# A change to a kernel

A Trainium2 kernel in raw Bass. Each change is traced through the code before it is run; then its result is given, and at the end why.

## The inputs

From the reference program:

~~~python
D_MODEL = 1024
BATCH = 1
SEQ = 1024
DEPTH = 1
GRID_W = 64
CTX_LEN = 256
HEAD_DIM = 64
N_Q_HEADS = 12
N_KV_HEADS = 4
Q_PER_KV = N_Q_HEADS // N_KV_HEADS
ATTN_WIDTH = N_Q_HEADS * HEAD_DIM
KV_WIDTH = N_KV_HEADS * HEAD_DIM
N_FOURIER_GROUPS = 4
FOURIER_GROUP_DIM = 64
FOURIER_WIDTH = N_FOURIER_GROUPS * FOURIER_GROUP_DIM
MIX_WIDTH = FOURIER_WIDTH + ATTN_WIDTH
IN_WIDTH = FOURIER_WIDTH + ATTN_WIDTH + 2 * KV_WIDTH
Q_BLOCK = 128
ROPE_BASE = 10000.0
N_EXPERTS = 16
EC_CAPACITY_FACTOR = 2
D_EXPERT = 2048
N_MOD = 6
NORM_EPS = 1e-6
kernel_name = "hymba_fnet_gqa_ec_moe_dit"
_drawn_inputs = setup_inputs
def setup_inputs(seed: int = 0) -> dict:
    key = jax.random.key(seed)
    ks = jax.random.split(key, 20)
    f32 = jnp.float32
    nrm = lambda k, shp, s: jax.random.normal(k, shp, f32) * s
    return {
        "x": nrm(ks[0], (BATCH, SEQ, D_MODEL), 1.0),
        "c": nrm(ks[1], (BATCH, D_MODEL), 1.0),
        "ctx": nrm(ks[2], (BATCH, CTX_LEN, D_MODEL), 1.0),
        "c_ctx": nrm(ks[3], (D_MODEL,), 1.0),
        "w_mod": nrm(ks[4], (DEPTH, D_MODEL, N_MOD * D_MODEL), 0.5 * D_MODEL ** -0.5),
        "b_mod": nrm(ks[5], (DEPTH, N_MOD * D_MODEL), 0.02),
        "norm_mix_g": 1.0 + nrm(ks[6], (DEPTH, D_MODEL), 0.1),
        "norm_ffn_g": 1.0 + nrm(ks[7], (DEPTH, D_MODEL), 0.1),
        "w_in": nrm(ks[8], (DEPTH, D_MODEL, IN_WIDTH), D_MODEL ** -0.5),
        "w_four": nrm(ks[9], (DEPTH, N_FOURIER_GROUPS, FOURIER_GROUP_DIM, FOURIER_GROUP_DIM), FOURIER_GROUP_DIM ** -0.5),
        "q_norm_g": 1.0 + nrm(ks[10], (DEPTH, HEAD_DIM), 0.1),
        "k_norm_g": 1.0 + nrm(ks[11], (DEPTH, HEAD_DIM), 0.1),
        "w_out": nrm(ks[12], (DEPTH, MIX_WIDTH, D_MODEL), MIX_WIDTH ** -0.5),
        "w_router": nrm(ks[13], (DEPTH, D_MODEL, N_EXPERTS), D_MODEL ** -0.5),
        "w_gate": nrm(ks[14], (DEPTH, N_EXPERTS, D_MODEL, D_EXPERT), D_MODEL ** -0.5),
        "w_up": nrm(ks[15], (DEPTH, N_EXPERTS, D_MODEL, D_EXPERT), D_MODEL ** -0.5),
        "w_down": nrm(ks[16], (DEPTH, N_EXPERTS, D_EXPERT, D_MODEL), D_EXPERT ** -0.5),
        "final_norm_g": 1.0 + nrm(ks[17], (D_MODEL,), 0.1),
    }
def setup_inputs(seed=0):
    import zlib
    import numpy as np
    out = dict(_drawn_inputs(seed))
    spreads = {}
    factors = {'ctx': 8.0,
     'c_ctx': 3.504,
     'b_mod': 4.156,
     'norm_mix_g': 4.409,
     'norm_ffn_g': 3.05,
     'q_norm_g': 8.0,
     'k_norm_g': 8.0}
    for name, (base, spread) in spreads.items():
        noise = np.random.default_rng([zlib.crc32(name.encode()), seed]).standard_normal(out[name].shape)
        drawn = base * np.exp(spread * noise) if base else spread * noise
        out[name] = __import__('jax').numpy.asarray(drawn.astype(out[name].dtype))
    for name, factor in factors.items():
        out[name] = (out[name] * factor).astype(out[name].dtype)
    return out
~~~

## The kernel

This version passes the check below. Parts that the changes do not touch are left out, as marked.

~~~python
from contextlib import ExitStack
import numpy as np
import concourse.bass as bass
from concourse import mybir
P = 128
D = 1024
N = 1024
L = 256
HD = 64
NQ, NKV = 12, 4
REP = NQ // NKV
FG, FD = 4, 64
FW = FG * FD
QW, KW = NQ * HD, NKV * HD
IN = FW + QW + 2 * KW
QK = QW + KW
# ... lines 17 to 23 left out
KD = D // P
TL, TC = N // P, L // P
TS = TL + TC
KEYS = N + L
HALF = N // 2 + 1
UC = 512
UM = 256
# ... lines 31 to 39 left out
def constants():
    n, m = np.arange(N)[:, None], np.arange(HALF)[None, :]
    turn = 2 * np.pi * ((n * m) % N) / N
# ... lines 43 to 45 left out
    two = np.eye(P // FD)
# ... lines 47 to 54 left out
    rope = np.stack([cos, sin]).astype(np.float32)
    return {"dft": dft, "chan": chan, "rope": rope}
def build(nc, a, out):
    ctx = ExitStack()
    def dram(name, shape, dt):
        return nc.dram_tensor(name, shape, dt, kind="Internal").ap()
    def sem(name):
        return ctx.enter_context(nc.semaphore(name))
    def sb(name, shape, dt=F32, where=ctx):
        return where.enter_context(nc.sbuf_tensor(name, shape, dt))
    x_d = a["x"].rearrange("b (t p) d -> (b t) p d", p=P)
    ctx_d = a["ctx"].rearrange("b (t p) d -> (b t) p d", p=P)
    out_d = out.rearrange("b (t p) d -> (b t) p d", p=P)
    w_mod = a["w_mod"][0].rearrange("(k p) n -> p k n", p=P)
    w_in = a["w_in"][0].rearrange("(k p) n -> p k n", p=P)
# ... lines 70 to 72 left out
    def row(v):
        return v.partition_broadcast(P)
    q_d = dram("q_scratch", [TL, P, NQ * 2 * P], F32)
    h2_d = dram("h2_scratch", [N, D], F32)
    acc_d = dram("acc_scratch", [N, D], F32)
    with ctx:
        psum = ctx.enter_context(nc.psum_tensor("banks", [P, 8, 512], F32))
        ident = sb("ident", [P, P])
        ones = sb("ones", [P, P])
        rows = sb("rows", [P, 4, D])
        G1, SH2, SC2, G2 = range(4)
        aff = sb("aff", [E, N])
        eps_c = sb("eps_c", [P, 2])
        K = ExitStack()
        ks = sb("ks", [P, NKV, KEYS], F32R, K)
        vs = sb("vs", [P, TS, NKV, 2, HD], F32R, K)
        f_tok = sb("f_tok", [P, TL, FW], F32, K)
        y_t = sb("y_t", [P, 2, N], F32, K)
        A = ExitStack()
        unit = [sb(f"unit{i}", [P, KD, UM], F32, A) for i in range(2)]
        win = sb("win", [P, KD, IN], F32, A)
        vec = sb("vec", [5 * KD, P], F32, A)
        c_sig = sb("c_sig", [P, KD, 2], F32, A)
        bg_col = sb("bg_col", [P, 3 * KD], F32, A)
        bm_col, g_col = bg_col[:, 0:2 * KD], bg_col[:, 2 * KD:3 * KD]
        mod_col = sb("mod_col", [P, 2, 2, KD], F32, A)
        xt = sb("xt", [P, D], F32, A)
        xn = sb("xn", [P, D], F32, A)
        junk = sb("junk", [P, D], mybir.dt.bfloat16, A)
        ht = [sb(f"ht{i}", [P, KD, P], F32, A) for i in range(2)]
        stat = sb("stat", [P, 4], F32, A)
        prj = sb("prj", [P, IN], F32, A)
        g_qk = sb("g_qk", [P, 2, HD], F32, A)
        rope = sb("rope", [P, 2, TL, HD], F32, A)
        sq = sb("sq", [P, QK], F32, A)
# ... lines 108 to 150 stand in the diff
            def _(sp):
                for r, v in ((0, a["c"].rearrange("b (k p) -> (b k) p", p=P)), (KD, a["c_ctx"].rearrange("(k p) -> k p", p=P)),
# ... lines 153 to 191 stand in the diff
                pool.memset(ones[:, :], 1.0)
                pool.memset(eps_c[:, 0:1], -0.5)
                pool.memset(eps_c[:, 1:2], EPS * D)
                pool.wait_ge(s["pool_order"], 1)
                pool.affine_select(out=ident[:, :], in_=ident[:, :], compare_op=ALU.not_equal, fill=1.0,
                                   base=0, pattern=[[-1, P]], channel_multiplier=1).then_inc(s["ident_done"], 1)
# ... lines 198 to 210 stand in the diff
                    after(pool, s["hl_done"], n)
                    pool.tensor_tensor(sq[:, c0:QK], prj[:, FW + c0:FW + QK], prj[:, FW + c0:FW + QK], ALU.mult).then_inc(s["pool_qk"], 1)
                    pool.tensor_copy(vs[:, n, :, 0, :], prj[:, FW + QK:IN].rearrange("p (h d) -> p h d", d=HD)).then_inc(s["pool_v"], 1)
                    if kind == "lat":
                        pool.tensor_copy(f_tok[:, n - TC, :], prj[:, 0:FW]).then_inc(s["f_done"], 1)
                    pool.wait_ge(s["ss16_done"], n + 1)
                    after(pool, s["hl_done"], n)
# ... lines 218 to 233 stand in the diff
                        act.wait_ge(s["cols_done"], 2)
                    j = 1 if kind == "ctx" else 0
                    for k in range(KD // 2):
                        i = act.activation(ht[par][:, k, :], psum[:, XT, k * P:(k + 1) * P], ACT.Identity,
                                           scale=mod_col[:, 0, j, k:k + 1], bias=mod_col[:, 1, j, k:k + 1])
                    i.then_inc(s["hTa"], 1)
                def two(n, par, kind):
                    act.wait_ge(s["proj_done"], n + 1)
                    c0 = 0 if kind == "lat" else FW + QW
                    after(act, s["pool_v"], n)
                    after(act, s["v_done"], n)
                    if not isinstance(n, int) or n > TC:
                        act.wait_ge(s["f_done"], n - TC)
                    pj = psum[:, PJ:PJ + 3, :].rearrange("p a n -> p (a n)")
                    act.activation(prj[:, c0:IN], pj[:, c0:IN], ACT.Copy).then_inc(s["prj_done"], 1)
                def three(n, par, kind):
# ... lines 250 to 267 stand in the diff
                def link(ins):
                    order[0] += 1
                    ins.then_inc(s["dve_order"], 1)
# ... lines 271 to 277 stand in the diff
                    link(dve.tensor_tensor(mod_col[:, 0, j, :], cols[:, 1, j, :], bg_col[:, KD:2 * KD], ALU.add))
                    i = dve.scalar_tensor_tensor(out=mod_col[:, 0, j, :], in0=mod_col[:, 0, j, :], scalar=1.0,
# ... lines 280 to 292 stand in the diff
                    for k in range(KD // 2, KD):
# ... lines 294 to 300 stand in the diff
                    if kind == "ctx":
                        base = first_order + n * CH["ctx"]
                    else:
                        base = first_order + TC * CH["ctx"] + (n - TC) * CH["lat"]
                    count = [0]
                    def chain(ins):
                        count[0] += 1
                        ins.then_inc(s["dve_order"], 1)
                        dve.wait_ge(s["dve_order"], base + count[0])
                    def hv(ap):
                        return ap.rearrange("p (h d) -> p h d", d=HD)
                    dve.wait_ge(s["prj_done"], n + 1)
                    dve.wait_ge(s["pool_v"], n + 1)
                    dve.tensor_tensor(vs[:, n, :, 1, :], hv(prj[:, FW + QK:IN]), vs[:, n, :, 0, :].bitcast(F32), ALU.subtract)
                    if kind == "lat":
                        dve.tensor_tensor(hv(qkn[:, 0:QW]), hv(prj[:, FW:FW + QW]),
                                          g_qk[:, 0, :].unsqueeze(1).broadcast_to([P, NQ, HD]), ALU.mult)
                    dve.tensor_tensor(hv(qkn[:, QW:QK]), hv(prj[:, FW + QW:FW + QK]),
                                      g_qk[:, 1, :].unsqueeze(1).broadcast_to([P, NKV, HD]), ALU.mult).then_inc(s["v_done"], 1)
                    dve.wait_ge(s["pool_qk"], n + 1)
                    dve.tensor_reduce(ss[:, 0, h0:NH], hv(sq[:, c0:QK]), AX, ALU.add).then_inc(s["ss16_done"], 1)
                    dve.wait_ge(s["rstd16_done"], n + 1)
                    chain(dve.tensor_tensor(hv(qkn[:, c0:QK]), hv(qkn[:, c0:QK]),
                                            ss[:, 0, h0:NH].unsqueeze(2).broadcast_to([P, nh, HD]), ALU.mult))
                    v = qkn
                    if kind == "lat":
                        t = n - TC
                        q5 = qkn[:, :].rearrange("p (h g s d) -> p h g s d", g=2, s=2, d=HD // 4)
                        r5 = rot[:, :].rearrange("p (h g s d) -> p h g s d", g=2, s=2, d=HD // 4)
                        for half in range(2):
                            tab = rope[:, 1, t, :].rearrange("p (g s d) -> p g s d", g=2, s=2)[:, :, half, :]
                            i = dve.tensor_tensor(r5[:, :, :, half, :], q5[:, :, :, 1 - half, :],
                                                  tab.unsqueeze(1).broadcast_to([P, NH, 2, HD // 4]), ALU.mult)
                        chain(i)
                        chain(dve.tensor_tensor(hv(qkn[:, :]), hv(qkn[:, :]),
                                                rope[:, 0, t, :].unsqueeze(1).broadcast_to([P, NH, HD]), ALU.mult))
                        chain(dve.tensor_tensor(rot[:, :], rot[:, :], qkn[:, :], ALU.add))
                        v = rot
                    if kind == "ctx":
                        after(dve, s["qkt_done"], n)
                    else:
                        after(dve, s["qkt_done"], (n - TC) * QTG + TC)
                    if kind == "lat":
                        vq = hv(v[:, 0:QW]).unsqueeze(2).broadcast_to([P, NQ, 2, HD])
                        dve.tensor_copy(hlq[:, :, 0, :, :], vq)
                    chain(dve.tensor_copy(hlk[:, :, 0, :], hv(v[:, QW:QK])))
                    if kind == "lat":
                        dve.tensor_tensor(hlq[:, :, 1, :, :], vq, hlq[:, :, 0, :, :].bitcast(F32), ALU.subtract)
# ... lines 349 to 375 stand in the diff
            @block.tensor
            def _(pe):
                pe.wait_ge(s["ident_done"], 1)
                pe.wait_ge(s["small_in"], 16 * 4)
                pe.transpose(psum[:, 6, 0:5 * KD], vec[:, :], ident[0:5 * KD, 0:5 * KD]).then_inc(s["vec_t"], 1)
# ... lines 381 to 393 stand in the diff
                    for k in range(KD):
                        i = pe.transpose(psum[:, XT + k // 4, (k % 4) * P:(k % 4 + 1) * P], xn[:, k * P:(k + 1) * P], ident[:, :])
                        if k % 4 == 3:
                            i.then_inc(s["xT_done"], 1)
# ... lines 398 to 444 stand in the diff
        K.close()
        nc_phase_m(nc, ctx, sem, sb, a, psum, ident, rows, aff, eps_c, h2_d, acc_d, w_gate, w_up, w_down, out_d)
def after(eng, sem_, v):
    if not (isinstance(v, int) and v <= 0):
        eng.wait_ge(sem_, v)
def nc_phase_b(nc, ctx, sem, sb, a, K, psum, ident, ones, rows, aff, eps_c, ks, vs, f_tok, y_t,
               q_d, h2_d, acc_d, x_d):
    G1, SH2, SC2, G2 = range(4)
    F = ExitStack()
    dft = sb("dft", [P, 2, TL, HALF + 1], F32, F)
    chan = sb("chan", [P, 3, P], F32, F)
    wf = sb("wf", [P, 2, P], F32, F)
    ab = sb("ab", [P, 2, 3, P], F32, F)
    gt = sb("gt", [P, 2, 2, HALF + 1], F32, F)
    s = {n: sem("f_" + n) for n in ("wf_zero", "chan_in", "dft_in", "ab_mm", "ab_done", "g_mm", "g_done", "y_mm", "y_done")}
    with nc.Block() as block:
        @block.sync
        def _(sp):
            for i in range(2):
# ... lines 464 to 485 left out
        def _(act):
            for c in range(2):
                for i in range(2):
                    act.wait_ge(s["g_mm"], 2 * c + i + 1)
                    act.activation(gt[:, c, i, 0:HALF - 1], psum[:, 2 * c + i, :], ACT.Copy).then_inc(s["g_done"], 1)
            for c in range(2):
                act.wait_ge(s["y_mm"], 3 * c + 1)
                act.activation(y_t[:, c, 0:HALF - 1], psum[:, 2 * c, :], ACT.Copy).then_inc(s["y_done"], 1)
# ... lines 494 to 541 left out
    s = {n: sem("b_" + n) for n in (
# ... lines 543 to 546 left out
    CH = [(0, 512), (512, 1024), (1024, KEYS)]
# ... lines 548 to 582 left out
    with nc.Block() as block:
        @block.sync
        def _(sp):
            sp.dma_start(wrt[:, :, :], a["w_router"][0].rearrange("(k p) e -> p k e", p=P)).then_inc(s["w_in"], 16)
            wo = a["w_out"][0]
            for g in range(NKV):
                half = (g % 2) * HD
                sp.dma_start(wout[half:half + HD, 3 * (g // 2):3 * (g // 2) + REP, :],
                             wo[FW + g * REP * HD:FW + (g + 1) * REP * HD, :].rearrange("(r p) n -> p r n", p=HD)).then_inc(s["w_in"], 16)
            sp.dma_start(wout[:, 6:8, :], wo[0:FW, :].rearrange("(k p) n -> p k n", p=P)).then_inc(s["w_in"], 16)
            def step(t, prev, cur):
                if cur:
                    after(sp, s["s_done"], t * NS)
                    sp.dma_start(qt[:, :, :, :].rearrange("p h a n -> p (h a n)").bitcast(F32), q_d[t]).then_inc(s["q_in"], 16)
                if prev:
                    after(sp, s["x2_done"], (t - 1) * 2)
                    sp.dma_start(xr[:, :], x_d[t - 1]).then_inc(s["x_in"], 16)
                    sp.wait_ge(s["x2_done"], t * 2)
                    sp.dma_start(acc_d.rearrange("(t p) d -> t p d", p=P)[t - 1], x2[:, :]).then_inc(s["x2_out"], 16)
                    sp.wait_ge(s["h2b"], t)
                    sp.dma_start(h2_d.rearrange("(t p) d -> t p d", p=P)[t - 1], h2[:, :]).then_inc(s["h2_out"], 16)
            schedule(step, sp)
            sp.wait_ge(s["x2_out"], 16 * TL)
            sp.wait_ge(s["h2_out"], 16 * TL)
        @block.gpsimd
        def _(pool):
            def step(t, prev, cur):
                use = use_numbers(prev, cur)
                if prev:
                    after(pool, s["x2_done"], 2 * (t - 1))
                    pool.tensor_copy(mix[:, 6:8, :], y_t[:, :, bass.ds((t - 1) * P, P)]).then_inc(s["ymix_done"], 1)
                for i in range(NQ):
                    if cur:
                        g, r = i // 3, i % 3
                        if r == 0:
                            if f"R{i}" in use:
                                pool.wait_ge(s["misc_mm"], misc(t, use[f"R{i}"]) + 1)
                        pool.wait_ge(s["rden_done"], NQ * t + i + 1)
                        pool.tensor_tensor(diag[g % 2][:, r, :], ident[:, :], rden[:, i:i + 1].broadcast_to([P, P]), ALU.mult).then_inc(s["diag_done"], 1)
                    if prev and i == 6:
                        pool.wait_ge(s["ss_done"], t)
                        pool.tensor_tensor(st2[:, 1:2], st2[:, 0:1], eps_c[:, 1:2], ALU.add).then_inc(s["mean"], 1)
                        pool.wait_ge(s["mean"], t)
                        pool.tensor_tensor(st2[:, 2:3], st2[:, 1:2], eps_c[:, 0:1], ALU.pow).then_inc(s["rstd_done"], 1)
            schedule(step, pool)
        @block.scalar
        def _(act):
            def step(t, prev, cur):
                use = use_numbers(prev, cur)
                fl = flushes(prev, cur)
                for i in range(NQ):
                    if i in fl:
# ... lines 635 to 637 left out
                        if fl[i] % 2 == 0:
                            act.activation(oth[0:HD, :], psum[HD:P, OB, 0:REP * P], ACT.Copy).then_inc(s["oth_done"], 1)
                        else:
                            act.activation(oth[HD:P, :], psum[0:HD, OB, 0:REP * P], ACT.Copy).then_inc(s["oth_done"], 1)
                        act.wait_ge(s["misc_mm"], misc(t, use[f"R{i}"]) + 1)
                        after(act, s["mix_done"], G)
                        act.activation(rbc[:, :], psum[:, MB, 0:REP * P], ACT.Copy).then_inc(s["misc_free"], 1)
                    ex = list(range(NCH)) if cur else []
                    its = items(i, prev, cur)
                    while ex or its:
                        if its:
# ... lines 649 to 653 left out
                            act.activation(pth[:, k % 4, :], psum[:, PTB + k % 2, 0:REP * P], ACT.Copy).then_inc(s["hi_done"], 1)
# ... lines 655 to 665 left out
                    if prev and i == 8:
                        act.wait_ge(s["misc_mm"], misc(t, use["HT0"]) + 1)
                        after(act, s["neg_done"], t - 1)
                        act.activation(h2t[:, 0:4, :].rearrange("p k n -> p (k n)"), psum[:, MB, :], ACT.Copy).then_inc(s["misc_free"], 1)
                    if prev and i == 9:
                        act.wait_ge(s["misc_mm"], misc(t, use["HT1"]) + 1)
                        act.activation(h2t[:, 4:8, :].rearrange("p k n -> p (k n)"), psum[:, MB, :], ACT.Copy).then_inc(s["misc_free"], 1)
# ... lines 673 to 680 left out
                    if prev and i == 11:
                        act.wait_ge(s["misc_mm"], misc(t, use["AF"]) + 1)
                        act.activation(aff[:, bass.ds((t - 1) * P, P)], psum[0:E, MB, 0:P], ACT.Copy).then_inc(s["misc_free"], 1)
            schedule(step, act)
        @block.vector
        def _(dve):
            def step(t, prev, cur):
# ... lines 688 to 690 left out
                base = 0 if isinstance(t, int) and t == 0 else PER0 + (t - 1) * PER
                count = [0]
                def chain(ins):
                    count[0] += 1
                    ins.then_inc(s["dve_order"], 1)
                    dve.wait_ge(s["dve_order"], base + count[0])
                for i in range(NQ):
# ... lines 698 to 705 left out
                    if i in fl:
                        G = 4 * t + fl[i]
                        par = fl[i] % 2
# ... lines 709 to 711 left out
                        dve.tensor_tensor(osum[h, :], psum[h, OB, 0:REP * P], oth[h, :], ALU.add).then_inc(s["osum_done"], 1)
# ... lines 713 to 729 left out
                    if prev and i in (4, 5):
# ... lines 731 to 733 left out
                        if j == 0:
                            dve.wait_ge(s["x_in"], 16 * t)
                            after(dve, s["x2_out"], 16 * (t - 1))
                            after(dve, s["h2a"], t - 1)
                        dve.tensor_tensor(x2[:, c], psum[:, MB, :], rows[:, G1, c], ALU.mult).then_inc(s["misc_free"], 1)
                        dve.wait_ge(s["misc_free"], misc(t, use[f"OP{j}"]) + 1)
                        dve.tensor_tensor(x2[:, c], x2[:, c], xr[:, c], ALU.add).then_inc(s["x2_done"], 1)
                    if prev and i == 6:
# ... lines 742 to 746 left out
                        dve.tensor_tensor(h2[:, :], h2[:, :], rows[:, SH2, :], ALU.add).then_inc(s["h2b"], 1)
# ... lines 748 to 757 left out
        def _(pe):
            pe.wait_ge(s["w_in"], 16 * 6)
            def step(t, prev, cur):
# ... lines 761 to 776 left out
                for i in range(NQ):
                    if cur:
                        for c, (lo, hi) in enumerate(CH):
# ... lines 780 to 784 left out
                            pe.matmul(o, qt[:, i, 1, :], ks[:, i // 3, lo:hi], start=False, stop=True).then_inc(s["s_done"], 1)
# ... lines 786 to 828 left out
                    if prev and i == 11:
                        misc_free("AF")
                        pe.transpose(psum[0:E, MB, 0:P], lg[:, 0, :], ident[:, :]).then_inc(s["misc_mm"], 1)
            schedule(step, pe)
    B.close()
def nc_phase_m(nc, ctx, sem, sb, a, psum, ident, rows, aff, eps_c, h2_d, acc_d, w_gate, w_up, w_down, out_d):
    G1, SH2, SC2, G2 = range(4)
    M = ExitStack()
    NU = 4
    CH = KD * UC // 2
    NJ = DE // UC
    unit = [sb(f"munit{i}", [P, KD * UC], F32, M) for i in range(NU)]
# ... lines 841 to 860 left out
    s = {n: sem("m_" + n) for n in (
# ... lines 862 to 864 left out
    unit_in = [sem(f"munit_in{i}") for i in range(NU)]
    NX = 4
    xa_in = [sem(f"xa_in{i}") for i in range(NX)]
    xa_out = [sem(f"xa_out{i}") for i in range(NX)]
# ... lines 869 to 872 left out
    with nc.Block() as block:
        @block.sync
        def _(sp):
            def load(e, k, src, cols):
                dst = unit[k % NU][:, :].rearrange("p (k n) -> p k n", n=cols)
# ... lines 878 to 883 left out
                sp.dma_start(dst, src).then_inc(unit_in[k % NU], 16)
# ... lines 885 to 904 left out
        def _(pool):
            pool.wait_ge(s["cols_done"], 2)
            pool.memset(carry[:, :], 0.0).then_inc(s["carried"], 1)
            def carrier(n):
                pool.wait_ge(s["carried"], n + 1)
                pool.tensor_tensor(carry[:, 1:2], carry[:, 0:1], carry[:, 0:1], ALU.add).then_inc(s["carried"], 1)
            def gather(e):
                after(pool, s["x_in"], 16 * e)
                pool.tensor_copy(idx_g[:, :], icol[:, bass.ds(e, 1)]).then_inc(s["idx_g"], 1)
# ... lines 914 to 916 left out
                pool.indirect_dma_start(out=xe[:, :], out_offset=None, in_=h2_d,
                                        in_offset=bass.IndirectOffsetOnAxis(ap=idx_g[:, 0:1], axis=0)).then_inc(s["x_in"], 16)
            def scatter(e):
                after(pool, s["y_out"], 16 * e)
                pool.tensor_copy(idx_s[:, :], icol[:, bass.ds(e, 1)])
                pool.tensor_copy(gate_s[:, :], gcol[:, bass.ds(e, 1)]).then_inc(s["sel_done"], 1)
# ... lines 923 to 925 left out
                pool.indirect_dma_start(out=acc_d, out_offset=bass.IndirectOffsetOnAxis(ap=idx_s[:, 0:1], axis=0),
                                        in_=ysc[:, :], in_offset=None, compute_op=ALU.add).then_inc(s["y_out"], 16)
# ... lines 928 to 934 left out
            for t in range(TL):
                pool.wait_ge(s["a_done"], t + 1)
                pool.tensor_tensor(fst[:, t, 1:2], fst[:, t, 0:1], eps_c[:, 1:2], ALU.add).then_inc(s["mean"], 1)
# ... lines 938 to 940 left out
        def _(act):
            def x_part(e, half):
                act.wait_ge(s["x_mm"], 2 * e + half + 1)
                after(act, s["up_mm"], NJ * e)
                act.activation(x_hi[:, 4 * half:4 * half + 4, :].rearrange("p k n -> p (k n)"), psum[:, XB, :], ACT.Copy).then_inc(s["x_a"], 1)
# ... lines 946 to 957 left out
            def turn(e, j):
                st = NJ * e + j
                act.wait_ge(s["ht_mm"], st + 1)
                if not (isinstance(e, int) and e == 0 and j < 2):
                    act.wait_ge(s["down_mm"], st - 1)
                act.activation(hidt[j % 2][:, :, :].rearrange("p k n -> p (k n)"), psum[:, HB, :], ACT.Copy).then_inc(s["ht_done"], 1)
# ... lines 964 to 998 left out
        def _(dve):
# ... lines 1000 to 1010 left out
            dve.tensor_copy(gcol[:, :], psum[:, 0, 0:E]).then_inc(s["cols_done"], 1)
            dve.tensor_copy(icol[:, :], psum[:, 1, 0:E]).then_inc(s["cols_done"], 1)
# ... lines 1013 to 1034 left out
            def expert(e, first, last):
                for j in range(NJ):
                    ahead = j < NJ - 1 or not last
# ... lines 1038 to 1063 left out
        def _(pe):
# ... lines 1065 to 1095 left out
            def turn(e, j):
                st = NJ * e + j
                pe.wait_ge(s["hid_done"], st + 1)
                after(pe, s["ht_done"], st)
                for k in range(4):
                    i = pe.transpose(psum[:, HB, k * P:(k + 1) * P], hid[j % 2][:, k * P:(k + 1) * P], ident[:, :])
                i.then_inc(s["ht_mm"], 1)
# ... lines 1103 to 1154 left out
~~~

## The check

Each version is built for the chip and then run in the instruction-level simulator with its race detector on. The run must end, and the outputs must be finite and agree with the reference within bounds. A version can fail by a data race, a semaphore race, a deadlock, NaN or inf, wrong values, a read of memory that it has not written, or a refusal by the build. The simulator fills memory that was never written with NaN and refuses most reads of bytes that still belong to an earlier tile.

## Change 1, to the kernel above

~~~diff
--- before.py
+++ after.py
@@ -108,43 +108,42 @@
         ss = sb("ss", [P, 4, NH], F32, A)
         qkn = sb("qkn", [P, QK], F32, A)
         rot = sq
-        c_wide = prj[:, 0:KD * P].rearrange("p (k n) -> p k n", n=P)
+        c_wide = xt[:, :].rearrange("p (k n) -> p k n", n=P)
         hlq = sb("hlq", [P, NQ, 2, 2, HD], F32R, A)
         hlk = sb("hlk", [P, NKV, 2, HD], F32R, A)
         qst = sb("qst", [P, NQ, 2, P], F32, A)
+        c_rows = qst[0:2, :, :, :].rearrange("p h a n -> p (h a n)")
+        row_unit = [unit[i][:, :, :] for i in range(2)] + [win[:, :, i * UM:(i + 1) * UM] for i in range(6)]
         s = {n: sem(n) for n in (
-            "ident_done", "f_done", "small_in", "tables_in", "vec_t", "silu_done", "wide_done", "cols_done",
+            "ident_done", "f_done", "small_in", "tables_in", "vec_t", "silu_done", "wide_done", "c_row_done", "c_col_done", "cols_done",
             "win_in", "x_in", "ss_done", "rstd_done", "xn_done", "xT_done", "hTa", "hTb", "proj_done",
             "prj_done", "pool_qk", "ss16_done", "rstd16_done", "hl_done", "pool_v", "v_done", "qkt_done",
             "qkt_act", "qkt_dve", "q_out", "row_mm", "row_done", "unit_used", "norm_row_in",
             "mean_done", "dve_order", "pool_order", "eps_done")}
         unit_in = [sem(f"unit_in{i}") for i in range(2)]
+        row_in = [sem(f"row_in{i}") for i in range(8)]
         NC_UNITS, NR_UNITS = 2 * D // UM, 4 * D // UM
-        def pipeline(eng, one, two, three, early=False):
-            def step(s_, par, first, mid, last):
-                if first:
-                    one(s_ + 1, 1 - par, first)
-                if last and early:
-                    three(s_ - 1, 1 - par, last)
-                if mid:
-                    two(s_, par, mid)
-                if last and not early:
-                    three(s_ - 1, 1 - par, last)
-            step(-1, 1, "ctx", None, None)
-            step(0, 0, "ctx", "ctx", None)
-            step(1, 1, "lat", "ctx", "ctx")
-            step(2, 0, "lat", "lat", "ctx")
-            step(3, 1, "lat", "lat", "lat")
-            step(4, 0, "lat", "lat", "lat")
+        def pipeline(eng, stages):
+            def step(s_, par):
+                for stage, ahead in stages:
+                    n = s_ + ahead
+                    if not isinstance(n, int):
+                        stage(n, (par + ahead) % 2, "lat")
+                    elif 0 <= n < TS:
+                        stage(n, n % 2, "ctx" if n < TC else "lat")
+            for s_ in range(-2, 4):
+                step(s_, s_ % 2)
             with eng.Fori(0, (TS - 6) // 2) as pair:
-                step(2 * pair + 5, 1, "lat", "lat", "lat")
-                step(2 * pair + 6, 0, "lat", "lat", "lat")
-            step(TS - 1, 1, None, "lat", "lat")
-            step(TS, 0, None, None, "lat")
+                step(2 * pair + 4, 0)
+                step(2 * pair + 5, 1)
+            for s_ in range(TS - 2, TS + 2):
+                step(s_, s_ % 2)
         def after(eng, sem_, v):
             if not (isinstance(v, int) and v <= 0):
                 eng.wait_ge(sem_, v)
         XT, PJ, QT = 0, 2, 5
+        ROW_BANKS = (0, 1, 7, 2, 3, 4)
+        EARLY = 5
         QTG = 7
         with nc.Block() as block:
             @block.sync
@@ -153,39 +152,47 @@
                              (2 * KD, a["b_mod"][0][0:2 * D].rearrange("(k p) -> k p", p=P)),
                              (4 * KD, a["norm_mix_g"][0].rearrange("(k p) -> k p", p=P))):
                     sp.dma_start(vec[r:r + v.shape[0], :], v).then_inc(s["small_in"], 16)
+                sp.dma_start(xt[:, :], ctx_d[0]).then_inc(s["x_in"], 16)
                 for u in range(NC_UNITS):
                     if u >= 2:
                         sp.wait_ge(s["unit_used"], u - 1)
                     sp.dma_start(unit[u % 2][:, :, :], w_mod[:, :, u * UM:(u + 1) * UM]).then_inc(unit_in[u % 2], 16)
-                    if u == 1:
+                for c in (2, 1, 0):
+                    sp.dma_start(win[:, :, c * 512:(c + 1) * 512], w_in[:, :, c * 512:(c + 1) * 512]).then_inc(s["win_in"], 16)
+                    if c == 2:
                         sp.dma_start(g_qk[:, 0, :], row(a["q_norm_g"][0])).then_inc(s["tables_in"], 16)
                         sp.dma_start(g_qk[:, 1, :], row(a["k_norm_g"][0])).then_inc(s["tables_in"], 16)
-                        sp.dma_start(rope[:, :, :, :], a["rope"].rearrange("a (t p) d -> p a t d", p=P)).then_inc(s["tables_in"], 16)
-                def one(n, par, kind):
-                    after(sp, s["xn_done"], n)
+                        sp.dma_start(rope[:, :, :, :], a["rope"].rearrange("a (t p) d -> p a t d", p=P)).then_inc(s["q_out"], 16)
+                def mod_unit(u):
+                    sp.dma_start(row_unit[u % 8], w_mod[:, :, (NC_UNITS + u) * UM:(NC_UNITS + u + 1) * UM]).then_inc(row_in[u % 8], 16)
+                def prep(n, par, kind):
+                    if isinstance(n, int) and n == 0:
+                        return
                     src = ctx_d[n] if kind == "ctx" else x_d[n - TC]
+                    sp.wait_ge(s["xn_done"], n)
                     sp.dma_start(xt[:, :], src).then_inc(s["x_in"], 16)
-                    if isinstance(n, int) and n == 0:
-                        sp.dma_start(win[:, :, :], w_in).then_inc(s["win_in"], 16)
-                def two(n, par, kind):
-                    pass
+                    if isinstance(n, int) and n == TC + 1:
+                        sp.dma_start(rows[:, :, :].rearrange("p a d -> p (a d)"), row(a["b_mod"][0][2 * D:6 * D])).then_inc(s["norm_row_in"], 16)
+                        sp.wait_ge(s["unit_used"], NC_UNITS)
+                        mod_unit(0)
+                        mod_unit(1)
                 def three(n, par, kind):
                     if kind == "lat":
-                        t = n - TC
+                        dst = q_d[n - TC]
                         sp.wait_ge(s["qkt_act"], (n + 1) * 4)
-                        sp.wait_ge(s["qkt_dve"], t * 3 + 3)
-                        sp.dma_start(q_d[t], qst[:, :, :, :].rearrange("p h a n -> p (h a n)")).then_inc(s["q_out"], 16)
-                pipeline(sp, one, two, three)
-                sp.dma_start(rows[:, :, :].rearrange("p a d -> p (a d)"), row(a["b_mod"][0][2 * D:6 * D])).then_inc(s["norm_row_in"], 16)
-                sp.wait_ge(s["hl_done"], TS)
-                sp.dma_start(sq[:, 0:D], row(a["norm_ffn_g"][0])).then_inc(s["norm_row_in"], 16)
-                for u in range(NC_UNITS, NC_UNITS + NR_UNITS):
-                    if u < NC_UNITS + 2:
-                        sp.wait_ge(s["unit_used"], u - 1)
-                    else:
-                        sp.wait_ge(s["row_mm"], u - 1 - NC_UNITS)
-                    sp.dma_start(unit[u % 2][:, :, :], w_mod[:, :, u * UM:(u + 1) * UM]).then_inc(unit_in[u % 2], 16)
-                sp.wait_ge(s["q_out"], 16 * TL)
+                        sp.wait_ge(s["qkt_dve"], (n + 1) * 3)
+                        sp.dma_start(dst, qst[:, :, :, :].rearrange("p h a n -> p (h a n)")).then_inc(s["q_out"], 16)
+                    if isinstance(n, int) and n == TS - 2:
+                        sp.wait_ge(s["proj_done"], TS)
+                        for u in range(2, 8):
+                            mod_unit(u)
+                        sp.wait_ge(s["xT_done"], 2 * TS)
+                        sp.dma_start(xn[:, :], row(a["norm_ffn_g"][0])).then_inc(s["norm_row_in"], 16)
+                pipeline(sp, ((prep, 2), (three, -2)))
+                for u in range(8, NR_UNITS):
+                    sp.wait_ge(s["row_mm"], u - 7)
+                    mod_unit(u)
+                sp.wait_ge(s["q_out"], 16 * (TL + 1))
             @block.gpsimd
             def _(pool):
                 pool.memset(ident[:, :], 0.0).then_inc(s["pool_order"], 1)
@@ -198,13 +205,13 @@
                 pool.memset(ss[:, 2, :], -0.5)
                 pool.memset(ss[:, 3, :], EPS * HD).then_inc(s["eps_done"], 1)
                 pool.wait_ge(s["eps_done"], 1)
-                def one(n, par, kind):
+                def prep(n, par, kind):
                     pool.wait_ge(s["ss_done"], n + 1)
                     after(pool, s["xn_done"], n)
                     pool.tensor_tensor(stat[:, 1:2], stat[:, 0:1], eps_c[:, 1:2], ALU.add).then_inc(s["mean_done"], 1)
                     pool.wait_ge(s["mean_done"], n + 1)
                     pool.tensor_tensor(stat[:, 2:3], stat[:, 1:2], eps_c[:, 0:1], ALU.pow).then_inc(s["rstd_done"], 1)
-                def two(n, par, kind):
+                def norm(n, par, kind):
                     c0 = 0 if kind == "lat" else QW
                     h0 = c0 // HD
                     pool.wait_ge(s["prj_done"], n + 1)
@@ -218,16 +225,20 @@
                     pool.tensor_tensor(ss[:, 1, h0:NH], ss[:, 0, h0:NH], ss[:, 3, h0:NH], ALU.add).then_inc(s["eps_done"], 1)
                     pool.wait_ge(s["eps_done"], n + 2)
                     pool.tensor_tensor(ss[:, 0, h0:NH], ss[:, 1, h0:NH], ss[:, 2, h0:NH], ALU.pow).then_inc(s["rstd16_done"], 1)
-                pipeline(pool, one, two, lambda n, par, kind: None)
+                pipeline(pool, ((norm, -1), (prep, 2)))
             @block.scalar
             def _(act):
                 act.wait_ge(s["vec_t"], 1)
                 act.activation(c_sig[:, :, :].rearrange("p k j -> p j k"),
                                psum[:, 6, 0:2 * KD].rearrange("p (j k) -> p j k", k=KD), ACT.Silu).then_inc(s["silu_done"], 1)
-                def one(n, par, kind):
+                for u in range(NC_UNITS):
+                    act.wait_ge(s["unit_used"], u + 1)
+                    act.activation(c_rows[:, u * UM:(u + 1) * UM], psum[0:2, u % 2, 0:UM], ACT.Copy).then_inc(s["c_row_done"], 1)
+                def prep(n, par, kind):
                     act.wait_ge(s["x_in"], 16 * (n + 1))
                     after(act, s["rstd_done"], n)
                     act.activation(junk[:, :], xt[:, :], ACT.Square, accum_out=stat[:, 0:1]).then_inc(s["ss_done"], 1)
+                def turn(n, par, kind):
                     act.wait_ge(s["xT_done"], 2 * n + 1)
                     after(act, s["proj_done"], n - 1)
                     if isinstance(n, int) and n == 0:
@@ -250,18 +261,17 @@
                     base = (n - TC) * QTG + TC
                     if kind == "ctx":
                         act.wait_ge(s["qkt_done"], n + 1)
-                        act.activation(ks[:, :, bass.ds(n * P, P)],
-                                       psum[:, QT + 0, :].rearrange("p (h n) -> p h n", n=P), ACT.Copy).then_inc(s["qkt_act"], 4)
+                        act.activation(ks[:, 0:2, bass.ds(n * P, P)],
+                                       psum[:, QT, 0:2 * P].rearrange("p (h n) -> p h n", n=P), ACT.Copy).then_inc(s["qkt_act"], 4)
                         return
-                    if not (isinstance(n, int) and n == TC):
-                        act.wait_ge(s["q_out"], (n - TC) * 16)
+                    act.wait_ge(s["q_out"], (n - TC + 1) * 16)
                     for j in range(0, QTG, 2):
                         act.wait_ge(s["qkt_done"], base + j + 1)
                         src = psum[:, QT, :].rearrange("p (h n) -> p h n", n=P)
                         dst = ks[:, :, bass.ds(n * P, P)] if j == 0 else \
                             qst[:, 2 * (j - 1):2 * j, :, :].rearrange("p h a n -> p (h a) n")
                         act.activation(dst, src, ACT.Copy).then_inc(s["qkt_act"], 1)
-                pipeline(act, one, two, three)
+                pipeline(act, ((turn, 1), (three, -2), (prep, 2), (two, 0)))
             @block.vector
             def _(dve):
                 order = [0]
@@ -271,7 +281,7 @@
                     dve.wait_ge(s["dve_order"], order[0])
                 dve.wait_ge(s["silu_done"], 1)
                 link(dve.tensor_copy(bg_col[:, :], psum[:, 6, 2 * KD:5 * KD]))
-                dve.wait_ge(s["unit_used"], NC_UNITS)
+                dve.wait_ge(s["c_col_done"], 1)
                 cols = psum[:, 7, 0:4 * KD].rearrange("p (m k j) -> p m j k", k=KD, j=2)
                 for j in range(2):
                     dve.tensor_tensor(mod_col[:, 1, j, :], cols[:, 0, j, :], bg_col[:, 0:KD], ALU.add)
@@ -280,13 +290,13 @@
                                                  in1=g_col, op0=ALU.add, op1=ALU.mult)
                     i.then_inc(s["cols_done"], 1)
                 dve.wait_ge(s["cols_done"], 2)
-                dve.wait_ge(s["tables_in"], 16 * 3)
                 first_order = order[0]
                 CH = {"lat": 5, "ctx": 2}
-                def one(n, par, kind):
+                def prep(n, par, kind):
                     dve.wait_ge(s["rstd_done"], n + 1)
                     after(dve, s["xT_done"], 2 * n)
                     dve.tensor_scalar(xn[:, :], xt[:, :], stat[:, 2:3], ROOT, ALU.mult, ALU.mult).then_inc(s["xn_done"], 1)
+                def turn(n, par, kind):
                     dve.wait_ge(s["xT_done"], 2 * n + 2)
                     after(dve, s["proj_done"], n - 1)
                     j = 1 if kind == "ctx" else 0
@@ -294,7 +304,13 @@
                         i = dve.tensor_scalar(ht[par][:, k, :], psum[:, XT + 1, (k - KD // 2) * P:(k - KD // 2 + 1) * P],
                                               mod_col[:, 0, j, k:k + 1], mod_col[:, 1, j, k:k + 1], ALU.mult, ALU.add)
                     i.then_inc(s["hTb"], 1)
-                def two(n, par, kind):
+                def norm(n, par, kind):
+                    if isinstance(n, int) and n == 0:
+                        dve.wait_ge(s["tables_in"], 16 * 2)
+                        dve.wait_ge(s["q_out"], 16)
+                    if isinstance(n, int) and n == TS - 2:
+                        dve.wait_ge(s["xn_done"], TS)
+                        dve.tensor_copy(c_wide, c_sig[:, :, 0:1].broadcast_to([P, KD, P])).then_inc(s["wide_done"], 1)
                     c0 = 0 if kind == "lat" else QW
                     h0 = c0 // HD
                     nh = NH - h0
@@ -349,27 +365,27 @@
                     dve.tensor_tensor(hlk[:, :, 1, :], hv(v[:, QW:QK]), hlk[:, :, 0, :].bitcast(F32), ALU.subtract).then_inc(s["hl_done"], 1)
                     assert count[0] == CH[kind]
                 def three(n, par, kind):
+                    base = (n - TC) * QTG + TC
                     if kind == "ctx":
+                        dve.wait_ge(s["qkt_done"], n + 1)
+                        dve.tensor_copy(ks[:, 2:4, bass.ds(n * P, P)],
+                                        psum[:, QT + 1, 0:2 * P].rearrange("p (h n) -> p h n", n=P)).then_inc(s["qkt_dve"], 3)
                         return
-                    base = (n - TC) * QTG + TC
-                    if not (isinstance(n, int) and n == TC):
-                        dve.wait_ge(s["q_out"], (n - TC) * 16)
+                    dve.wait_ge(s["q_out"], (n - TC + 1) * 16)
                     for j in range(1, QTG, 2):
                         dve.wait_ge(s["qkt_done"], base + j + 1)
                         dve.tensor_copy(qst[:, 2 * (j - 1):2 * j, :, :].rearrange("p h a n -> p (h a n)"),
                                         psum[:, QT + 1, :]).then_inc(s["qkt_dve"], 1)
-                pipeline(dve, one, two, three, early=True)
-                dve.wait_ge(s["f_done"], TL)
-                dve.tensor_copy(c_wide, c_sig[:, :, 0:1].broadcast_to([P, KD, P])).then_inc(s["wide_done"], 1)
+                pipeline(dve, ((turn, 1), (three, -2), (norm, -1), (prep, 2)))
                 dve.wait_ge(s["norm_row_in"], 32)
                 end = first_order + TC * CH["ctx"] + TL * CH["lat"]
                 order[0] = end
                 for u in range(NR_UNITS):
                     r = rows[:, u * UM // D, u * UM % D:u * UM % D + UM]
                     dve.wait_ge(s["row_mm"], u + 1)
-                    i = dve.tensor_tensor(r, psum[:, u % 2, 0:UM], r, ALU.add).then_inc(s["row_done"], 1)
+                    i = dve.tensor_tensor(r, psum[:, ROW_BANKS[u % 6], 0:UM], r, ALU.add).then_inc(s["row_done"], 1)
                 dve.wait_ge(s["row_done"], NR_UNITS)
-                dve.scalar_tensor_tensor(out=rows[:, SC2, :], in0=rows[:, SC2, :], scalar=1.0, in1=sq[:, 0:D],
+                dve.scalar_tensor_tensor(out=rows[:, SC2, :], in0=rows[:, SC2, :], scalar=1.0, in1=xn[:, :],
                                          op0=ALU.add, op1=ALU.mult).then_inc(s["row_done"], 1)
                 dve.wait_ge(s["row_done"], NR_UNITS + 1)
                 dve.tensor_scalar(rows[:, SC2, :], rows[:, SC2, :], ROOT, None, ALU.mult)
@@ -381,13 +397,17 @@
                 pe.wait_ge(s["silu_done"], 1)
                 for u in range(NC_UNITS):
                     pe.wait_ge(unit_in[u % 2], 16 * (u // 2 + 1))
-                    for j in range(UM // P):
-                        col = (u * (UM // P) + j) * 2
-                        for k in range(KD):
-                            i = pe.matmul(psum[:, 7, col:col + 2], unit[u % 2][:, k, j * P:(j + 1) * P], c_sig[:, k, :],
-                                          start=(k == 0), stop=(k == KD - 1))
+                    if u >= 2:
+                        pe.wait_ge(s["c_row_done"], u - 1)
+                    for k in range(KD):
+                        i = pe.matmul(psum[0:2, u % 2, 0:UM], c_sig[:, k, :], unit[u % 2][:, k, :],
+                                      start=(k == 0), stop=(k == KD - 1))
                     i.then_inc(s["unit_used"], 1)
-                def one(n, par, kind):
+                pe.wait_ge(s["c_row_done"], NC_UNITS)
+                for b in range(2 * KD):
+                    i = pe.transpose(psum[:, 7, 2 * b:2 * b + 2], c_rows[:, b * P:(b + 1) * P], ident[0:2, 0:2])
+                i.then_inc(s["c_col_done"], 1)
+                def turn(n, par, kind):
                     pe.wait_ge(s["xn_done"], n + 1)
                     after(pe, s["hTa"], n)
                     after(pe, s["hTb"], n)
@@ -398,47 +418,54 @@
                 def two(n, par, kind):
                     pe.wait_ge(s["hTa"], n + 1)
                     pe.wait_ge(s["hTb"], n + 1)
-                    if isinstance(n, int) and n == 0:
-                        pe.wait_ge(s["win_in"], 16)
+                    if isinstance(n, int) and n in (0, TC):
+                        pe.wait_ge(s["win_in"], 16 if n == 0 else 48)
                     after(pe, s["prj_done"], n)
                     for c in ((1, 0, 2) if kind == "lat" else (2,)):
                         for k in range(KD):
                             i = pe.matmul(psum[:, PJ + c, :], ht[par][:, k, :], win[:, k, c * 512:(c + 1) * 512],
                                           start=(k == 0), stop=(k == KD - 1))
                     i.then_inc(s["proj_done"], 1)
+                def mod_row(u):
+                    if u == 0:
+                        pe.wait_ge(s["wide_done"], 1)
+                        pe.wait_ge(s["hTa"], TS)
+                        pe.wait_ge(s["hTb"], TS)
+                    if u == 3:
+                        pe.wait_ge(s["prj_done"], TS)
+                    pe.wait_ge(row_in[u % 8], 16 * (u // 8 + 1))
+                    if u >= 6:
+                        pe.wait_ge(s["row_done"], u - 5)
+                    for k in range(KD):
+                        i = pe.matmul(psum[:, ROW_BANKS[u % 6], 0:UM], c_wide[:, k, :], row_unit[u % 8][:, k, :],
+                                      start=(k == 0), stop=(k == KD - 1))
+                    i.then_inc(s["row_mm"], 1)
                 def three(n, par, kind):
+                    if isinstance(n, int) and n == TS - 1:
+                        for u in range(EARLY):
+                            mod_row(u)
                     pe.wait_ge(s["hl_done"], n + 1)
                     q32 = hlq[:, :, :, :, :].rearrange("p h a b d -> p (h a b d)").bitcast(F32)
                     k32 = hlk[:, :, :, :].rearrange("p h a d -> p (h a d)").bitcast(F32)
                     for j in range(QTG if kind == "lat" else 1):
-                        if j % 2 == 0:
-                            if j == 0:
-                                after(pe, s["qkt_act"], n * 4)
-                            else:
-                                pe.wait_ge(s["qkt_act"], n * 4 + j // 2)
-                        elif j == 1:
-                            after(pe, s["qkt_dve"], (n - TC) * 3)
-                        else:
-                            pe.wait_ge(s["qkt_dve"], (n - TC) * 3 + j // 2)
+                        if j == 0:
+                            after(pe, s["qkt_act"], n * 4)
+                            after(pe, s["qkt_dve"], n * 3)
+                        elif j % 2 == 0:
+                            pe.wait_ge(s["qkt_act"], n * 4 + j // 2)
+                        elif j > 1:
+                            pe.wait_ge(s["qkt_dve"], n * 3 + j // 2)
                         for b in range(4):
                             if j == 0:
                                 src = k32[:, b * P:(b + 1) * P]
                             else:
                                 src = q32[:, (4 * (j - 1) + b) * P:(4 * (j - 1) + b + 1) * P]
-                            i = pe.transpose(psum[:, QT + j % 2, b * P:(b + 1) * P], src, ident[:, :])
+                            bank, col = (QT + b // 2, b % 2) if kind == "ctx" else (QT + j % 2, b)
+                            i = pe.transpose(psum[:, bank, col * P:(col + 1) * P], src, ident[:, :])
                         i.then_inc(s["qkt_done"], 1)
-                pipeline(pe, one, two, three)
-                pe.wait_ge(s["wide_done"], 1)
-                for u in range(NR_UNITS):
-                    pe.wait_ge(unit_in[u % 2], 16 * ((u + NC_UNITS) // 2 + 1))
-                    if u >= 2:
-                        pe.wait_ge(s["row_done"], u - 1)
-                    else:
-                        pe.wait_ge(s["hTa"], TS)
-                        pe.wait_ge(s["hTb"], TS)
-                    for k in range(KD):
-                        i = pe.matmul(psum[:, u % 2, 0:UM], c_wide[:, k, :], unit[u % 2][:, k, :], start=(k == 0), stop=(k == KD - 1))
-                    i.then_inc(s["row_mm"], 1)
+                pipeline(pe, ((three, -2), (turn, 1), (two, 0)))
+                for u in range(EARLY, NR_UNITS):
+                    mod_row(u)
         A.close()
         nc_phase_b(nc, ctx, sem, sb, a, K, psum, ident, ones, rows, aff, eps_c, ks, vs, f_tok, y_t,
                    q_d, h2_d, acc_d, x_d)
~~~

### Trace

1. Hunks in diff order.
 - Setup: `c_wide` moves from `prj` to `xt`. `c_rows` aliases `qst[0:2]`. `row_unit` aliases two units and six `win` slices. New names are `c_row_done`, `c_col_done`, `row_in[8]`, `ROW_BANKS`, `EARLY`. `pipeline` now takes a stage list run in list order.
 - SP: early `xt` load, `w_in` in three DMAs on `win_in`, rope counted on `q_out`, and new places for the row units and the norm row (now into `xn`).
 - Pool: order is norm(-1), prep(+2).
 - ACT: copies `c_rows`, splits prep from turn, moves half of the ctx key copies to DVE, order is turn(+1), three(-2), prep(+2), two(0).
 - DVE: waits `c_col_done`, order is turn(+1), three(-2), norm(-1), prep(+2), `c_wide` written in norm(TS-2).
 - PE: row-form modulation matmuls, 16 small transposes, `mod_row`, order is three(-2), turn(+1), two(0).

2. Does the new modulation path give the same columns? `psum[0:2, u % 2, 0:UM]` has M=2 from `c_sig[:, k, :]` and N=256, inside one bank. NC_UNITS = 2*1024/256 = 8, so `c_rows` uses 2048 of 12*2*128 = 3072 elements. Block b covers columns b*128 and lands at bank 7, columns 2b and 2b+1. `cols` reads "(m k j)" with b = 8m+k, which agrees. Bank reuse is held by `pe.wait_ge(s["c_row_done"], u - 1)`. For u=2 it waits 1, the copy of u=0. ACT waits `unit_used` u+1. The transposes wait `c_row_done` 8. The path is ordered and legal.

3. Is `c_rows` overwritten too soon? The first writes of `qst` come in three(2), downstream of `cols_done`, which follows `c_col_done`. It is safe.

4. Can `win_in` >= 16 be met by the wrong DMA? SP issues c=2, then 1, then 0, with `.then_inc(s["win_in"], 16)` each and no wait between. PE at n=0 waits 16 and reads `win` columns 1024:1536. The Trainium skill's page "DMA: Bandwidth & Descriptors" states that completion is not FIFO per issuing engine, and that two DMAs in flight on one semaphore can fill a count early. On the chip this wait does not prove c=2 has landed. Whether the simulator's detector treats one queue's DMAs as ordered is not shown. This remains a possible semaphore race. The wait for 48 at n=TC is a full total.

5. Does rope on `q_out` confuse later waits? DVE norm(0) waits `q_out` 16 while the rope DMA is the only one issued. Store n=2 depends on DVE norm(2), so it comes later. ACT and DVE three(n) wait (n-TC+1)*16: n=2 gives 16, n=3 gives 32 (rope plus store 2). The final wait is 16*9 = 144 for one rope and eight stores. These agree.

6. Trips of the new `pipeline`: TS = 10. Steps are -2..3, then pairs 4..7 in `Fori(0, 2)`, then 8..11. Each stage reaches n = 0..9 once. In step s, PE runs three(s-2), turn(s+1), two(s). ACT runs turn(s+1), three(s-2), prep(s+2), two(s).

7. Early steps by hand. At step -1, PE turn(0) gives `xT_done` 2 and ACT turn(0) waits 1. At step 2, PE three(0) is ctx, so `range(1)`: only j=0, no inner wait, then `qkt_done` 1, then turn(3) gives `xT_done` 8. ACT turn(3) waits 7, passes, and then three(0) waits `qkt_done` 1 and raises `qkt_act` to 4. DVE raises `qkt_dve` to 3. At step 3, PE three(1) waits `qkt_act` 4 and `qkt_dve` 3, both available. PE turn(4) brings `xT_done` to 10. ACT three(1) brings `qkt_act` to 8, and DVE brings `qkt_dve` to 6. No trouble for ctx tiles.

8. Step 4, the first with a latent tile in three. Can PE finish three(2) before ACT has done its own three(2)?
 - PE j=0: waits `qkt_act` 8 and `qkt_dve` 6, passes; the transposes raise `qkt_done` to 3.
 - PE j=1: no wait in the new branches, writes bank 6, `qkt_done` 4.
 - PE j=2: `pe.wait_ge(s["qkt_act"], n * 4 + j // 2)` is 2*4+1 = 9.
 - The ninth increment is ACT three(2), j=0: `act.activation(dst, src, ACT.Copy).then_inc(s["qkt_act"], 1)`.
 - ACT's list puts turn(5) before three(2). turn(5) begins `act.wait_ge(s["xT_done"], 2 * n + 1)`, that is 11.
 - `xT_done` stands at 2*5 = 10 from PE turns 0..4. The eleventh increment is in PE turn(5), and PE's list puts that after three(2).
 PE waits for ACT at `qkt_act` 9, and ACT waits for PE at `xT_done` 11. Both sit in the same step, so this is a closed cycle.

9. Could another engine break it? Only ACT increments `qkt_act`, and only PE transposes increment `xT_done`. DVE at step 4 also begins with turn(5), waiting `xT_done` 12, so it cannot run its own three(2) either. The wait is in engine program order, so timing cannot reorder it. In the old code PE ran one (the turn transposes) before three in each step, so that order did not have this cycle. The loop expression `2 * pair + 4` starts at pair = 0 with n = 2 in three and n = 5 in turn, the same numbers.

10. Remaining places, briefly. `c_wide` in `xt` is written after `xn_done` 10, when no load of `xt` remains. `xn` is refilled after `xT_done` 20. `win` slices are refilled after `proj_done` 10. `mod_row(0)` to `mod_row(4)` use banks 0, 1, 7, 2, 3, with `hTa`/`hTb` and `prj_done` waits covering the earlier readers. `row_in` has one DMA in flight per slot, because `mod_unit(u)` for u>=8 waits `row_mm` u-7. None of these is reached past step 4 anyway.

11. Weighing: the circular wait at step 4 is certain on every schedule. The shared `win_in` count is met earlier in time, but it is only a possible finding that depends on how queue order is modelled. The forecast is that the run stops with PE at `qkt_act` >= 9 and ACT at `xT_done` >= 11.

Verdict before the run: it deadlocks (chance of passing: 3 in 100).

### Result

The version deadlocked.

~~~text
DeadlockException: Deadlock detected!
simulate(): machine quiescent with 13 timeline(s) still parked — deadlock:
  Core 0: ACT waits for PE, PE waits for ACT.
  The program has branches, so an instruction said to be still to come may never run.
  Core 0: ACT is stuck at I-461 (RegisterAlu, just before kernel.py:248): xT_done (Sem115) is 10 and must be >= 11. PE I-1410 (Matmult, kernel.py:415) would add 1, but comes 30 instructions after I-1368, where PE is stuck; 5 more instructions would add to it.
  Core 0: PE is stuck at I-1368 (Matmult, kernel.py:464): qkt_act (Sem127) is 8 and must be >= 9. ACT I-485 (Activation, kernel.py:273) would add 1, but comes 8 instructions after I-461, where ACT is stuck; 23 more instructions would add to it.
  Core 0: DVE is stuck at I-746 (RegisterAlu, just before kernel.py:304): xT_done (Sem115) is 10 and must be >= 12. PE I-1410 (Matmult, kernel.py:415) would add 1, but comes 30 instructions after I-1368, where PE is stuck; 5 more instructions would add to it.
  Core 0: PL is stuck at I-283 (EventSemaphore, just before kernel.py:225): ss16_done (Sem121) is 3 and must be >= 4. DVE I-791 (TensorReduce, kerne
~~~

## Trying a fix

Step 8 found it: PE I-1368 needs `qkt_act` 9 (has 8), ACT I-461 `xT_done` 11 (has 10); DVE's 12 waits behind too. PE must turn first. Step 4's shared `win_in` is split too, as a precaution: the later two loads' increments are ordered after neither PE's wait nor c=2's increment.

~~~diff
--- before.py
+++ after.py
@@ -159,5 +159,5 @@
                     sp.dma_start(unit[u % 2][:, :, :], w_mod[:, :, u * UM:(u + 1) * UM]).then_inc(unit_in[u % 2], 16)
                 for c in (2, 1, 0):
-                    sp.dma_start(win[:, :, c * 512:(c + 1) * 512], w_in[:, :, c * 512:(c + 1) * 512]).then_inc(s["win_in"], 16)
+                    sp.dma_start(win[:, :, c * 512:(c + 1) * 512], w_in[:, :, c * 512:(c + 1) * 512]).then_inc(s["small_in"] if c == 2 else s["win_in"], 16)
                     if c == 2:
                         sp.dma_start(g_qk[:, 0, :], row(a["q_norm_g"][0])).then_inc(s["tables_in"], 16)
@@ -420,5 +420,5 @@
                     pe.wait_ge(s["hTb"], n + 1)
                     if isinstance(n, int) and n in (0, TC):
-                        pe.wait_ge(s["win_in"], 16 if n == 0 else 48)
+                        pe.wait_ge(s["small_in"] if n == 0 else s["win_in"], 16 * 5 if n == 0 else 32)
                     after(pe, s["prj_done"], n)
                     for c in ((1, 0, 2) if kind == "lat" else (2,)):
@@ -464,5 +464,5 @@
                             i = pe.transpose(psum[:, bank, col * P:(col + 1) * P], src, ident[:, :])
                         i.then_inc(s["qkt_done"], 1)
-                pipeline(pe, ((three, -2), (turn, 1), (two, 0)))
+                pipeline(pe, ((turn, 1), (three, -2), (two, 0)))
                 for u in range(EARLY, NR_UNITS):
                     mod_row(u)
~~~

PE turn(5) now depends only on step 3, so `xT_done` reaches 12 before three(2) needs ACT and DVE. The c=2 load raises `small_in` from 64 to 80; SP issues it after `unit_used` 6, hence after PE's wait for 64. The other two loads total 32 on `win_in`. No semaphore or space is added. The main risk is a fault past step 4 that the deadlock hid, in the refills or the early row units; none was found by hand. Chance of passing: 84 in 100.

The patched version passed the check.

The run confirms that the patched version ends and passes the simulator's check; it was not run on a chip. The edit to PE's order cures the deadlock. What is given up is PE's three-first order; the early start on the c=2 slice stays. The try's "PE must turn first" is too strong: three(-2) ahead of turn(+1) on both ACT and DVE would also match PE.

## Why change 1 failed

The rule comes from the code: on each queue, a wait may not stand ahead of work that the awaited producer itself needs first. Before the change PE ran `one`, which holds the x transposes, before `three`, as ACT ran its own `one` before its `three`, and `w_in` was a single DMA, so its wait for 16 was a full total.

The Trainium skill's page "DMA: Bandwidth & Descriptors" says that DMAs in flight on one semaphore can fill its count before the first has landed; the deadlock does not rest on `win_in`. A chip would hang too, since the skill's page "Debugging Trainium Hangs" names unsatisfiable semaphore waits as a usual cause.

The trace in hindsight. The forecast was right. Steps 8 and 9 decided it, and they hold: step 8's counts are those of the message, and so is step 9's DVE wait of 12. Step 9 does not spell out that DVE's order would close a cycle of its own at j=3, although it notes that DVE cannot reach three(2). Step 4's doubt over `win_in` was no part of this failure: the run got past PE's wait for 16 and reported no race there. The deadlock report shows no fault there, and the patched version removes the doubt. Step 5's count of `q_out` stands in the patched version, which reached its end.

To carry over. When a software pipeline's stages are reordered per engine, follow the waits between engines within one step: no engine may wait for something that another engine does only after work which the first engine has yet to supply. A stage that hands data back and forth within itself, as `three` does, is the first place to look; two stages that hand data in opposite directions can close the same cycle.
